# A change to a kernel

A Trainium2 kernel in Tile. Each change is traced through the code before it is run; then its result is given, and at the end why.

## The inputs

From the reference program:

~~~python
D_MODEL = 2048
BATCH = 1
SEQ = 256
DEPTH = 1
HEAD_DIM = 64
N_MIXERS = 4
HEADS_PER_MIXER = 8
GROUP_WIDTH = HEADS_PER_MIXER * HEAD_DIM
MIX_WIDTH = N_MIXERS * GROUP_WIDTH
N_HEADS_TOTAL = N_MIXERS * HEADS_PER_MIXER
SCALE = HEAD_DIM ** -0.5
REL_BUCKETS = 32
REL_MAX_DIST = 2048
DILATED_CONFIGS = ((128, 1), (512, 4), (2048, 16))
SWA_WINDOW = 128
SWA_KV_HEADS = 2
MOBA_BLOCK = 256
MOBA_TOPK = 3
NSA_KV_HEADS = 2
NSA_CMP_BLOCK = 32
NSA_CMP_STRIDE = 16
NSA_CMP_HIDDEN = 128
NSA_SLC_BLOCK = 64
NSA_SLC_TOPN = 16
NSA_WINDOW = 512
BAND_BLOCK = 128
QUERY_CHUNK = 64
N_EXPERTS = 16
N_EXPERT_GROUPS = 4
TOPK_GROUPS = 1
TOPK_EXPERTS = 2
D_EXPERT = 512
NORM_EPS = 1e-6
NEG_INF = -1e30
KV_B = SWA_KV_HEADS * HEAD_DIM
KV_D = NSA_KV_HEADS * HEAD_DIM
IN_COLS = sum(IN_SIZES)
kernel_name = "hybrid_parallel_heads_moe"
_drawn_inputs = setup_inputs
def setup_inputs(seed: int = 0) -> dict:
    key = jax.random.key(seed)
    ks = jax.random.split(key, 24)
    f32 = jnp.float32
    def nrm(k, shape, sc):
        return jax.random.normal(k, shape, f32) * sc
    D, E, F = D_MODEL, N_EXPERTS, D_EXPERT
    cin = NSA_CMP_BLOCK * HEAD_DIM
    return {
        "x": nrm(ks[0], (BATCH, SEQ, D), 1.0),
        "c": nrm(ks[1], (BATCH, D), 1.0),
        "rel_bias": nrm(ks[2], (REL_BUCKETS, N_HEADS_TOTAL), 0.5),
        "router_w": nrm(ks[3], (D, E), D ** -0.5),
        "router_bias": nrm(ks[4], (E,), 0.01),
        "norm1_g": 1.0 + nrm(ks[5], (DEPTH, D), 0.02),
        "norm2_g": 1.0 + nrm(ks[6], (DEPTH, D), 0.02),
        "ada_w": nrm(ks[7], (DEPTH, D, 6 * D), 0.3 * D ** -0.5),
        "ada_b": nrm(ks[8], (DEPTH, 6 * D), 0.02),
        "w_in": nrm(ks[9], (DEPTH, D, IN_COLS), D ** -0.5),
        "nsa_pe_k": nrm(ks[10], (DEPTH, NSA_CMP_BLOCK, HEAD_DIM), 0.5),
        "nsa_pe_v": nrm(ks[11], (DEPTH, NSA_CMP_BLOCK, HEAD_DIM), 0.5),
        "nsa_cmp_w1_k": nrm(ks[12], (DEPTH, cin, NSA_CMP_HIDDEN), cin ** -0.5),
        "nsa_cmp_w2_k": nrm(ks[13], (DEPTH, NSA_CMP_HIDDEN, HEAD_DIM), NSA_CMP_HIDDEN ** -0.5),
        "nsa_cmp_w1_v": nrm(ks[14], (DEPTH, cin, NSA_CMP_HIDDEN), cin ** -0.5),
        "nsa_cmp_w2_v": nrm(ks[15], (DEPTH, NSA_CMP_HIDDEN, HEAD_DIM), NSA_CMP_HIDDEN ** -0.5),
        "sinks": nrm(ks[16], (DEPTH, HEADS_PER_MIXER), 0.5),
        "mix_norm_g": 1.0 + nrm(ks[17], (DEPTH, N_MIXERS, GROUP_WIDTH), 0.02),
        "w_out": nrm(ks[18], (DEPTH, MIX_WIDTH, D), MIX_WIDTH ** -0.5),
        "exp_w_gate": nrm(ks[19], (DEPTH, E, D, F), D ** -0.5),
        "exp_w_up": nrm(ks[20], (DEPTH, E, D, F), D ** -0.5),
        "exp_w_down": nrm(ks[21], (DEPTH, E, F, D), F ** -0.5),
        "final_g": 1.0 + nrm(ks[22], (D,), 0.02),
    }
def setup_inputs(seed=0):
    import zlib
    import numpy as np
    out = dict(_drawn_inputs(seed))
    spreads = {}
    factors = {'norm1_g': 8.0,
     'norm2_g': 5.009,
     'nsa_pe_k': 5.829,
     'nsa_cmp_w2_k': 2.691,
     'sinks': 35.458,
     'mix_norm_g': 8.0,
     'final_g': 8.109}
    for name, (base, spread) in spreads.items():
        noise = np.random.default_rng([zlib.crc32(name.encode()), seed]).standard_normal(out[name].shape)
        drawn = base * np.exp(spread * noise) if base else spread * noise
        out[name] = __import__('jax').numpy.asarray(drawn.astype(out[name].dtype))
    for name, factor in factors.items():
        out[name] = (out[name] * factor).astype(out[name].dtype)
    return out
~~~

## The kernel

This version passes the check below. Parts that the changes do not touch are left out, as marked.

~~~python
import math
from contextlib import ExitStack
import ml_dtypes
import numpy as np
import concourse.bass as bass
import concourse.tile as tile
from concourse import mybir
from concourse._compat import with_exitstack
F32 = mybir.dt.float32
F32R = mybir.dt.float32r
BF = mybir.dt.bfloat16
I32 = mybir.dt.int32
AF = mybir.ActivationFunctionType
OP = mybir.AluOpType
AX = mybir.AxisListType
PSUM = bass.MemoryType.PSUM
D = 2048
S = 256
KC = D // 128
NE = 16
NP = NE // 2
F = 512
CAP = 64
VEC = {(n, b) for n in ("sc2", "g2") for b in range(4)}
TAIL = [("g2", b) for b in range(4)]
NEG = -1e30
EPS = 1e-6
TINY = float(np.finfo(np.float32).tiny)
MIX = {"A": 0, "B": 1, "C": 2, "D": 3}
# ... lines 30 to 36 stand in the diff
    dist = np.maximum(d, 0)
    with np.errstate(divide="ignore"):
        large = 16 + (np.log(np.maximum(dist, 1).astype(np.float32) / np.float32(16))
                      / np.float32(math.log(2048 / 16)) * np.float32(16)).astype(np.int32)
    bucket = np.where(dist < 16, dist, np.minimum(large, 31))
    onehot = ((np.arange(32)[:, None] == bucket[None, :]) & (d >= 0)[None, :]).astype(np.float32)
    count = ((d >= 0) & (d <= 128)).astype(int) + ((d >= 0) & (d % 4 == 0) & (d <= 512)) \
        + ((d >= 0) & (d % 16 == 0) & (d <= 2048))
    rows = [count == 0, (d < 0) | (d > 127), d < 0] + [count == 2] * 3 + [count == 3] * 3
    line = np.concatenate([onehot] * 3 + [np.stack(rows).astype(np.float32)]).astype(bf)
    extra = np.zeros((9, 32), np.float32)
    extra[0, 0:8] = NEG
    extra[1, 8:16] = NEG
# ... lines 50 to 58 left out
    ident = np.eye(128, dtype=np.float32)
# ... lines 60 to 69 left out
    iota = np.broadcast_to(np.arange(64, dtype=np.float32), (128, 64))
    consts = np.concatenate(
        [ident, upper, selm, sel24, ok.reshape(128, 32), cadd.reshape(128, 32), iota], axis=1)
    return {"k_line": line, "k_extra": extra, "k_const": np.ascontiguousarray(consts.astype(np.float32))}
class Slot:
    def __init__(self, pool, tag, parts, bufs):
        self.pool, self.tag, self.parts, self.bufs = pool, tag, parts, bufs
        self.given = self.done = 0
    def take(self, name):
        if self.given == 0:
            self.tile = self.pool.tile([128, UNIT * self.parts], F32, name=name, tag=self.tag, bufs=self.bufs)
        part = self.tile[:, UNIT * self.given:UNIT * self.given + UNIT]
        self.given += 1
        return part
class Stream:
    def __init__(self, nc, units, limit):
        self.nc, self.units, self.pos, self.limit = nc, units, 0, limit
        self.free, self.live = [], {}
    def add_slots(self, pool, names, parts=1, bufs=None):
        self.free += [s for n in names for s in [Slot(pool, n, parts, bufs)] for _ in range(parts)]
        self.pump()
    def pump(self):
        while self.free and self.pos < len(self.units):
            key, load = self.units[self.pos]
            if self.pos == self.limit:
                self.free = [s for s in self.free if s.parts == 1]
                self.limit = -1
                continue
            if key is None:
                load()
                self.pos += 1
                continue
            slot = self.free.pop(0)
            t = slot.take("u" + "".join(c for c in str(key) if c.isalnum()))
# ... lines 104 to 109 stand in the diff
        slot = self.live.pop(key)[1]
        slot.done += 1
        if slot.done == slot.parts:
            slot.given = slot.done = 0
            if slot.parts == 1 or self.limit >= 0:
                self.free += [slot] * slot.parts
        self.pump()
@with_exitstack
def hybrid_trunk_kernel(
    ctx: ExitStack, tc: tile.TileContext,
    x, ada_w, ada_b, w_in, w1k, w1v, w_out, exp_w_gate, exp_w_up, exp_w_down, final_g,
    pack_rows, pack_rows2, pack_cols, k_line, k_extra, k_const, out,
):
    nc = tc.nc
    V, A, P, G = nc.vector, nc.scalar, nc.tensor, nc.gpsimd
    mm = nc.tensor.matmul
# ... lines 126 to 130 left out
    def ada_units(col, key, n, kn):
        def mk(u):
            return lambda t: nc.sync.dma_start(
                t.rearrange("p (k n) -> p k n", k=kn), adaT[:, kn * u:kn * u + kn, col:col + n])
        return [((key, u), mk(u)) for u in range(KC // kn)]
    wtiles = [("D", "q", 0, 3840), ("D", "q", 1, 4096), ("D", "kdc", 0, 4352), ("D", "ks", 0, 4608),
              ("D", "kw", 0, 4864), ("D", "g", 0, 5120)]
# ... lines 138 to 141 left out
    def win_units(i):
        m, kind, j, col = wtiles[i]
        if kind == "g":
            return [((("w", i), 0), lambda t: nc.sync.dma_start(
                t[:, 0:384].rearrange("p (k n) -> p k n", k=KC), winT[:, :, col:col + 24]))]
        def mk(u):
            return lambda t: nc.sync.dma_start(
                t.rearrange("p (k n) -> p k n", k=4), winT[:, 4 * u:4 * u + 4, col:col + 256])
# ... lines 150 to 157 left out
    def pair_units(p):
# ... lines 159 to 164 left out
        return [((("gu", p), k, g), mkg(k, g)) for k in range(KC) for g in range(2)] \
            + [((("dn", p, n), f), mkd(n, f)) for n in range(4) for f in range(4)]
# ... lines 167 to 179 left out
    units = []
    for j in range(8):
        units += ada_tile(("sc1", j))
        if j == 0:
            units += [(None, lambda t=t: nc.sync.dma_start(xt[:, t, :], x[0, 128 * t:128 * t + 128, :])) for t in range(2)]
        units += [early_unit(2 * j)] + ada_tile(("sh1", j)) + [early_unit(2 * j + 1)]
        if NEARLY > 4 and j % 2:
            units.append(win_units(4)[j // 2])
    nphase0 = len(units)
# ... lines 189 to 198 left out
    for n, key in enumerate(wkeys):
        if n in (0, 2):
            order += [("w1", "kv"[n // 2], u) for u in range(2)]
        order.append(("w",) + key)
        while fi < len(akeys) and fi * (len(wkeys) - 1) < (n + 1) * len(akeys):
            order.append(("a",) + akeys[fi])
            fi += 1
    order += [("a",) + k for k in akeys[fi:]]
    for it in order:
        if it[0] == "w":
            units.append(win_units(it[1][1])[it[2]])
        elif it[0] == "w1":
            units.append(w1_units(it[1], {"k": w1k, "v": w1v}[it[1]])[it[2]])
        else:
            units.append(ada_block(it[1])[it[2]])
    order2, fi = [], 0
    akeys2 = [(k, u) for k in tail for u in range(8)]
    for i in range(32):
        order2.append(("o", i // 8, i % 8))
        while fi < len(akeys2) and fi * 31 < (i + 1) * len(akeys2):
            order2.append(("a",) + akeys2[fi])
            fi += 1
    order2 += [("a",) + k for k in akeys2[fi:]]
    for it in order2:
        units.append(wout_units(it[1])[it[2]] if it[0] == "o" else ada_block(it[1])[it[2]])
    for p in range(NP):
        units += pair_units(p)
    stream = Stream(nc, units, nphase0)
    const = ctx.enter_context(tc.tile_pool(name="const", bufs=1, side="left"))
# ... lines 228 to 230 left out
    attp = attn_ctx.enter_context(tc.tile_pool(name="attp", bufs=1, side="left", reuse_waits="tile"))
    h_ctx = ctx.enter_context(ExitStack())
    hp = h_ctx.enter_context(tc.tile_pool(name="hp", bufs=1, side="right", reuse_waits="tile"))
    def ps(tag, shape, name=None, dt=F32):
        return psum.tile(shape, dt, name=name or tag, tag=tag, bufs={"mm": 2, "S": 2, "PT": 2}.get(tag, 1))
    xt = const.tile([128, 2, D], F32, name="xt")
    rows = attp.tile([128, 128], F32, name="rows", tag="sq", bufs=2)
    nc.sync.dma_start(rows, pack_rows)
    ident = const.tile([128, 128], F32, name="ident")
    nc.sync.dma_start(ident, k_const[:, 0:128])
    kc = const.tile([128, 408], F32, name="kc")
# ... lines 242 to 246 left out
    pkc = const.tile([128, 280], F32, name="pkc")
# ... lines 248 to 251 left out
    A.dma_start(tabs[96:105, :], k_extra)
    stream.add_slots(ring1, [f"r{i}" for i in range(RING)])
    stream.add_slots(attp, ["qk", "qk"], 2, 2)
    ident = ident[:]
    upper, selm, sel24 = kc[:, 0:128], kc[:, 128:256], kc[:, 256:280]
    cok = kc[:, 280:312].rearrange("p (t n) -> p t n", t=2)
    cadd = kc[:, 312:344].rearrange("p (t n) -> p t n", t=2)
    iota = kc[:, 344:408]
    w2s = {"k": pk[:, 0:64], "v": pk[:, 64:128]}
    tab3 = pk[0:96, 128:160]
    rows2 = pk2[:]
    sink, rbias = pkc[:, 0:8], pkc[:, 8:24]
# ... lines 264 to 270 stand in the diff
        s = small([128, n], f"rs_s{n}")
        A.activation(s, v, AF.Sqrt)
        if not newton:
            V.reciprocal(dst, s)
            return
        r = small([128, n], f"rs_r{n}")
        V.reciprocal(r, s)
        t = small([128, n], f"rs_t{n}")
        V.tensor_tensor(t, r, r, OP.mult)
        V.tensor_tensor(t, t, v, OP.mult)
        V.tensor_scalar(t, t, -0.5, 1.5, OP.mult, OP.add)
        V.tensor_tensor(dst, r, t, OP.mult)
    rT = const.tile([128, 128], F32, name="rT")
    pt = ps("ada", [128, 128])
    P.transpose(pt, rows[:], ident)
    V.tensor_copy(rT, pt)
    cT = const.tile([128, 16], F32, name="cT")
    A.activation(cT, pt[:, 0:16], AF.Silu)
    abT, g1n = rT[:, 16:112], rT[:, 112:128]
    cB = const.tile([128, 16, 32], F32, name="cB")
    V.tensor_copy(cB, cT[:].unsqueeze(2).broadcast_to([128, 16, 32]))
    for o in (16, 64):
        V.tensor_scalar(abT[:, o:o + 16], abT[:, o:o + 16], 1.0, None, OP.add)
    gT = const.tile([128, 64], F32, name="gT")
    pt = ps("ada", [128, 64])
    P.transpose(pt, rows2, ident[0:64, 0:64])
# ... lines 297 to 303 left out
    V.tensor_tensor(r1, tab3, t1[:], OP.subtract)
    V.tensor_copy(t2, r1)
    V.tensor_tensor(r1, r1[:], t2[:], OP.subtract)
# ... lines 307 to 309 left out
    ssx = const.tile([128, 8], F32, name="ssx")
    vx = const.tile([128, 2], F32, name="vx")
    rx = const.tile([128, 2], F32, name="rx")
    rxb = attp.tile([128, 256], F32, name="rxb", tag="rb", bufs=1)
    xT = attp.tile([128, KC, 256], F32, name="xT", tag="oT")
    def norm1():
        for t in range(2):
            for q in range(4):
                junk = ps("S", [128, 512], name="junk")
                A.activation(junk, xt[:, t, 512 * q:512 * q + 512], AF.Square, accum_out=ssx[:, 4 * t + q:4 * t + q + 1])
        V.tensor_reduce(vx, ssx[:].rearrange("p (t q) -> p t q", t=2), AX.X, OP.add)
        V.tensor_scalar(vx, vx, 1.0 / D, EPS, OP.mult, OP.add)
        rsqrt(rx, vx[:], 2)
        pt = ps("pv", [128, 256])
        for t in range(2):
            dg = small([128, 128], "dg", bufs=2)
            V.tensor_scalar(dg, ident, rx[:, t:t + 1], None, OP.mult)
            mm(pt[:, 128 * t:128 * t + 128], ones[:], dg[:], start=True, stop=True)
        V.tensor_copy(rxb, pt)
    def ada_acc(key, us, acc, kn, width):
        if acc is None:
            acc = ps("ada", [128, width])
        for u in us:
            w = stream.get((key, u)).rearrange("p (k n) -> p k n", k=kn)
# ... lines 334 to 338 left out
        for u in us:
            stream.done((key, u))
# ... lines 341 to 343 left out
        A.copy(ev[:, 0:width], acc)
        return ev
    def ada_acc_v(key, u, acc):
        if acc is None:
            acc = small([128, 512], "ada_ev")
        w = stream.get((key, u)).rearrange("p (k n) -> p k n", k=2)
        for kk in range(2):
# ... lines 351 to 353 left out
            else:
                V.scalar_tensor_tensor(acc, w[:, kk, :], cT[:, k:k + 1], acc[:], OP.mult, OP.add)
        stream.done((key, u))
        return acc
    def ada_cols(ev, n, dst, off, gain=None, one=None, tag="PT"):
# ... lines 359 to 361 left out
        V.tensor_tensor(dst, pc[:], abT[:, off:off + n], OP.add)
        if gain is not None:
            V.tensor_tensor(dst, dst, gain, OP.mult)
    def spread(cols, dst):
        pr = ps("ada", [128, 4, 128], name="ada_r")
        for i in range(4):
            dg = small([128, 128], "dg", bufs=2)
            V.tensor_scalar(dg, ident, cols[:, i:i + 1], None, OP.mult)
            mm(pr[:, i, :], ones[:], dg[:], start=True, stop=True)
        A.copy(dst, pr[:].rearrange("p i n -> p (i n)"))
    A1 = const.tile([128, KC], F32, name="A1")
    B1 = const.tile([128, KC], F32, name="B1")
    A2 = const.tile([128, KC], F32, name="A2")
    B2 = const.tile([128, KC], F32, name="B2")
    g1c = const.tile([128, KC], F32, name="g1c")
    g2c = const.tile([128, KC], F32, name="g2c")
# ... lines 378 to 380 left out
    def bias_tiles(i):
        pb = ps("S", [128, 16, 32])
# ... lines 383 to 386 left out
        (A.copy if i % 2 else V.tensor_copy)(o, pb[:])
# ... lines 388 to 397 left out
    G.memset(zero, 0.0)
# ... lines 399 to 402 left out
    def halves(w, tag="whi", tag2="wlo", pool=None):
        hi = (pool or hp).tile([128, 1024], F32R, name="whi", tag=tag, bufs=2)
        A.copy(hi, w)
        lo = (pool or hp).tile([128, 1024], F32R, name="wlo", tag=tag2, bufs=2)
        V.tensor_tensor(lo, w, hi[:].bitcast(F32), OP.subtract)
        return hi[:], lo[:]
    early = [bank(tag) for tag in ("mm", "mm", "PT", "PT", "S")[:NEARLY]]
    esp = {}
    def early_split(k):
        esp[k] = halves(stream.get(("we", k)))
        stream.done(("we", k))
    def early_mms(k):
        hi, lo = esp.pop(k)
# ... lines 416 to 420 left out
    def early_split5(u):
        esp["5", u] = halves(stream.get((("w", 4), u)), "v", "v", attp)
        stream.done((("w", 4), u))
    def early_mms5(u):
        hi, lo = [a.rearrange("p (k n) -> p k n", k=4) for a in esp.pop(("5", u))]
# ... lines 426 to 430 left out
    def x_transposes(k):
        pt = ps("S", [128, 2, 256], name="xtr")
        for i in range(2):
            for t in range(2):
                P.transpose(pt[:, i, 128 * t:128 * t + 128], xt[:, t, 128 * (k + i):128 * (k + i) + 128], ident)
        V.tensor_tensor(xT[:, k:k + 2, :], pt[:], rxb[:].unsqueeze(1).broadcast_to([128, 2, 256]), OP.mult)
    def hidden(j):
        for k in (2 * j, 2 * j + 1):
            hs = attp.tile([128, 256], F32, name="hs", tag="hs", bufs=2)
            V.tensor_scalar(hs, xT[:, k, :], A1[:, k:k + 1], B1[:, k:k + 1], OP.mult, OP.add)
            A.copy(Hh[:, k, :], hs[:])
            V.tensor_tensor(Hl[:, k, :], hs[:], Hh[:, k, :].bitcast(F32), OP.subtract)
# ... lines 443 to 482 left out
    for i, (m, kind, j, col) in enumerate(wtiles):
        if i < NEARLY:
            continue
        if kind == "g":
            pieces.append((i, 0))
# ... lines 488 to 490 left out
    def split(n):
        key = (("w", pieces[n][0]), pieces[n][1])
        if wtiles[key[0][1]][1] != "g":
            split_out[n] = halves(stream.get(key))
            stream.done(key)
    acc_banks = {}
    def piece_mms(n):
        i, u = pieces[n]
        m, kind, j, col = wtiles[i]
        if kind == "g":
            w = stream.get((("w", i), 0))[:, 0:384].rearrange("p (k n) -> p k n", k=KC)
            o = ps("mm", [128, 256], name="gacc")
# ... lines 503 to 507 left out
            stream.done((("w", i), 0))
            gs = attp.tile([128, 256], F32, name="gs", tag="rb", bufs=1)
            G.memset(gs, 0.0)
# ... lines 511 to 517 left out
            qkv["D"]["g"] = gt
            return
        hv, lv = [a.rearrange("p (k n) -> p k n", k=4) for a in split_out.pop(n)]
        if u == 0:
            acc_banks[i] = bank("mm")
        for cc in range(2):
            o = acc_banks[i][:, cc, :]
            for kk in range(4):
                k = 4 * u + kk
                last = k == KC - 1 and cc == 1
                if kind == "v":
                    ts = slice(128 * cc, 128 * cc + 128)
# ... lines 530 to 536 left out
    def transposed_v(vT, dst):
        pv = ps("PT", [128, 2, 128], name="vtr")
        for t in range(2):
            P.transpose(pv[:, t, :], vT[:, 128 * t:128 * t + 128], ident)
        V.tensor_copy(dst, pv[:])
    def evac(i):
        m, kind, j, col = wtiles[i]
        b = acc_banks.pop(i) if i >= NEARLY else early[i]
        b = [b[:, cc, :] for cc in range(2)]
        q = qkv[m]
        if kind == "q":
            if j == 0:
                q["q"] = new(m, "q", [128, 4, 256])
            A.mul(q["q"][:, 2 * j, :], b[0], 0.125)
            A.mul(q["q"][:, 2 * j + 1, :], b[1], 0.125)
        elif kind == "k":
            if j == 0:
                q["k"] = new(m, "k", [128, 4, 256])
            A.copy(q["k"][:, 2 * j, :], b[0])
            A.copy(q["k"][:, 2 * j + 1, :], b[1])
        elif kind == "v":
            if j == 0:
                q["v"] = new(m, "v", [128, 2, 512])
            A.copy(q["v"][:, 0, 256 * j:256 * j + 256], b[0])
            A.copy(q["v"][:, 1, 256 * j:256 * j + 256], b[1])
        elif kind == "kdc":
            for nm, bb in (("k", b[0]), ("v", b[1])):
                q["c" + nm] = attp.tile([128, 256], F32, name="dc" + nm, tag="dc" + nm)
                (A.copy if nm == "k" else V.tensor_copy)(q["c" + nm], bb)
        else:
# ... lines 567 to 570 left out
            for v in range(2):
                for o in range(2):
                    (A.copy if o == v else V.tensor_copy)(
# ... lines 574 to 578 left out
    def compress():
        q = qkv["D"]
        for nm in "kv":
# ... lines 582 to 584 left out
            for g in range(2):
                for par in range(2):
                    mm(z[64 * par:64 * par + 64, g, :], ident[:, 64 * g:64 * g + 64], src[:, par, :],
                       start=True, stop=True)
            for g in range(2):
                zv = z[:, g, :].rearrange("p (m b) -> p b m", b=8)
                for a in range(2):
                    V.tensor_tensor(blk[:, 8 * a:8 * a + 8, g, :], zv[:, :, a:a + 15],
                                    peT[nm][:, 8 * a:8 * a + 8].unsqueeze(2).broadcast_to([128, 8, 15]), OP.add)
            yield
            hid = ps("pv", [128, 30], name="hid")
            for u in range(2):
                w1 = stream.get(("w1" + nm, u)).rearrange("p (c h) -> p c h", c=8)
# ... lines 598 to 600 left out
                stream.done(("w1" + nm, u))
# ... lines 602 to 604 left out
            if nm == "k":
# ... lines 606 to 609 left out
                G.memset(q["kc"], 0.0)
                for o in range(2):
                    V.tensor_copy(q["kc"][64 * o:64 * o + 64, :, o, :], kp[64 * o:64 * o + 64])
            else:
# ... lines 614 to 619 left out
                G.memset(vc, 0.0)
# ... lines 621 to 624 left out
    def cmp_probs():
        q = qkv["D"]
        sc = ps("S", [128, 2, 4, 32], name="scmp")
# ... lines 628 to 633 left out
        G.memset(pc, 0.0)
        pv = pc[:, :, :, 0:15]
        bc = lambda ap: ap[:, :, 0:15].unsqueeze(2).broadcast_to([128, 2, 8, 15])
        for t in range(2):
            V.tensor_tensor(pv[:, t].rearrange("p (m v) n -> p m v n", v=2),
                            sc[:, t, :, 0:30].rearrange("p m (v n) -> p m v n", v=2),
                            cadd[:, t:t + 1, 0:15].unsqueeze(1).broadcast_to([128, 4, 2, 15]), OP.add)
        st = attp.tile([128, 2, 8], F32, name="cst")
        V.tensor_reduce(st, pv, AX.X, OP.max)
        for t in range(2):
            V.tensor_tensor(pv[:, t], pv[:, t], st[:, t].unsqueeze(2).broadcast_to([128, 8, 15]), OP.subtract)
        yield
        for t in range(2):
            A.activation(pv[:, t], pv[:, t], AF.Exp)
            V.tensor_tensor(pv[:, t], pv[:, t], cok[:, t:t + 1, 0:15].broadcast_to([128, 8, 15]), OP.mult)
        V.tensor_reduce(st, pv, AX.X, OP.add)
        V.tensor_scalar(st, st, TINY, None, OP.max)
        V.reciprocal(st, st)
        V.tensor_tensor(st, st, q["g"][:, :, :, 0], OP.mult)
        for t in range(2):
            V.tensor_tensor(pv[:, t], pv[:, t], st[:, t].unsqueeze(2).broadcast_to([128, 8, 15]), OP.mult)
# ... lines 655 to 657 left out
        for g in range(2):
            for t in range(2):
                P.transpose(pp[:, g, 128 * t:128 * t + 128],
                            pc[:, t, 4 * g:4 * g + 4, :].rearrange("p h n -> p (h n)"), ident)
# ... lines 662 to 664 left out
    def attention(m):
# ... lines 666 to 668 left out
        if m == "D":
            yield from comp
            yield from cmp_probs()
        items = [(t, var) for t in range(4) for var in ((1, 2) if m == "D" else (0,))]
# ... lines 673 to 685 left out
        def scores(n):
            t, var = items[n]
            for v in range(2):
                sp = ps("S", [128, 384])
# ... lines 690 to 697 left out
                V.tensor_tensor_reduce(out=pr[:, 0:128], in0=sp[:, 0:128], in1=Th[:, 128:256], scale=1.0, scalar=-3e38,
                                       op0=OP.add, op1=OP.max, accum_out=mx[:, 0:1])
                V.tensor_tensor_reduce(out=pr[:, 128:384], in0=sp[:, 128:384], in1=Th, scale=1.0, scalar=-3e38,
                                       op0=OP.add, op1=OP.max, accum_out=mx[:, 1:2])
# ... lines 702 to 713 left out
        def normalise(n):
            t, var = items[n]
            for v in range(2):
                pr, den, es = probs[n, v]
                if es is not None:
                    V.tensor_tensor(den, den[:], es[:], OP.add)
                V.reciprocal(den, den)
                if m == "D":
# ... lines 722 to 724 left out
        def transp(n):
            for v in range(2):
                pr = probs.pop((n, v))[0]
                pp = ps("PT", [128, 384])
                for b in range(3):
                    P.transpose(pp[:, 128 * b:128 * b + 128], pr[:, 128 * b:128 * b + 128], ident)
                sb = attp.tile([128, 384], F32, name="probT", tag="probT", bufs=4)
                A.copy(sb, pp[:])
                PTs[n, v] = sb
        def values(n):
# ... lines 735 to 741 left out
            pT = [PTs.pop((n, v)) for v in range(2)]
            for v in range(2):
                if m == "D" and first:
                    h = head(t, v)
                    mm(oh[v], q["vc"][:, h // 4, h % 4, :], q["pcT"][:, h // 4, :], start=True, stop=False)
            for v in range(2):
                mm(oh[v], vtile(t, var, v, 0), pT[v][:, 0:256], start=first and m != "D", stop=False)
            for v in range(2):
                mm(oh[v][:, 128:256], vtile(t, var, v, 1), pT[v][:, 256:384], start=False, stop=last)
            if last:
                o = opv.pop(t)
                s = attp.tile([128, 256], F32, name="sq", tag="sq", bufs=2)
                A.activation(s, o[:], AF.Square)
                A.copy(oT[:, 4 * mi + t, :], o[:])
                sq[t] = s
        ssum = attp.tile([128, 256], F32, name="ssum", tag="dck", bufs=1)
        def sums(t):
            if t == 1:
                V.tensor_tensor(ssum, sq[0][:], sq[1][:], OP.add)
            elif t > 1:
                V.tensor_tensor(ssum, ssum[:], sq[t][:], OP.add)
# ... lines 763 to 777 left out
        mm(pb[:], ones[:], ssum[:], start=True, stop=True)
        V.tensor_scalar(ssum, pb[:], 1.0 / 512, EPS, OP.mult, OP.add)
# ... lines 780 to 791 left out
    def step(r):
        credit[0] += r
        while credit[0] >= 1:
            credit[0] -= 1
            while side and next(side[0], "end") == "end":
                side.pop(0)
    acc_of = {}
    def ada_finish(key, ev, one):
        nm, b = key
        d = slice(4 * b, 4 * b + 4)
        if nm == "sc2":
            ada_cols(ev, 4, A2[:, d], 64 + 4 * b, g2n[:, d], one=one and ones[:, 0:1])
        elif nm == "sh2":
            ada_cols(ev, 4, B2[:, d], 48 + 4 * b, one=one and ones[:, 0:1])
        else:
            ada_cols(ev, 4, (g1c if nm == "g1" else g2c)[:, d], (32 if nm == "g1" else 80) + 4 * b, one=one and ones[:, 0:1])
    late_cols = []
    def ada_item(key, u):
# ... lines 810 to 814 left out
        if u == 7:
            late_cols.append(lambda: ada_finish(key, acc_of.pop(key), vec or None))
# ... lines 817 to 821 left out
    for it in order:
        if it[0] == "w":
            i, u = pieces[pn]
            m = wtiles[i][0]
            for n in (pn, pn + 1):
                if n < len(pieces) and n not in split_out and (("w", pieces[n][0]), pieces[n][1]) in stream.live:
                    split(n)
            while late_cols:
                late_cols.pop(0)()
# ... lines 831 to 833 left out
            step({"D": 0, "C": 1.5, "A": 0.8, "B": 1.3}[m])
            if pn == len(pieces) or wtiles[pieces[pn][0]][0] != m:
                side.append(attention(m))
        elif it[0] == "a":
            ada_item(it[1], it[2])
    while late_cols:
        late_cols.pop(0)()
    h_ctx.close()
    op_ctx = ctx.enter_context(ExitStack())
    ohl = op_ctx.enter_context(tc.tile_pool(name="ohl", bufs=1, side="right", reuse_waits="tile"))
    Oh = ohl.tile([128, KC, 256], F32R, name="Oh")
    Ol = ohl.tile([128, KC, 256], F32R, name="Ol")
    def osplit(m):
        for t in range(4):
            ci = 4 * MIX[m] + t
            A.copy(Oh[:, ci, :], oT[:, ci, :])
            V.tensor_tensor(Ol[:, ci, :], oT[:, ci, :], Oh[:, ci, :].bitcast(F32), OP.subtract)
    while len(side) > 1:
        step(1)
# ... lines 853 to 867 stand in the diff
        G.memset(wr32, 0.0)
        V.tensor_tensor(wr32[:, :, 0:16], wr, A2[:].unsqueeze(2).broadcast_to([128, KC, 16]), OP.mult)
        wb = op.tile([128, KC, 16], F32, name="wb")
        V.tensor_tensor(wb, wr, B2[:].unsqueeze(2).broadcast_to([128, KC, 16]), OP.mult)
        wbs = op.tile([128, 16], F32, name="wbs")
        V.tensor_reduce(wbs, wb[:].rearrange("p k e -> p e k"), AX.X, OP.add)
        rt = ps("pv", [128, 256], name="rt")
    def router_part(n):
        for kk in range(0, 4, 2):
            px = ps("PT", [128, 2, 256])
            for i in range(2):
                k = 4 * n + kk + i
                for t in range(2):
                    P.transpose(px[:, i, 128 * t:128 * t + 128], xt[:, t, 128 * k:128 * k + 128], ident)
            xs = op.tile([128, 2, 256], F32, name="x1T", tag="x1T", bufs=2)
            A.copy(xs, px[:])
            for i in range(2):
                k = 4 * n + kk + i
                j = k % 4
                mm(rt[32 * j:32 * j + 32, :], wr32[:, k, :], xs[:, i, :], start=k < 4, stop=k >= 12,
# ... lines 888 to 892 left out
    for it in order2:
# ... lines 894 to 898 left out
        while late_cols:
            late_cols.pop(0)()
        if i == 6:
            attention_done()
        for ii in (i, i + 1):
            if ii < len(opieces) and ii not in osp and (("o", opieces[ii][0]), opieces[ii][1]) in stream.live:
                key = (("o", opieces[ii][0]), opieces[ii][1])
                osp[ii] = halves(stream.get(key), "whi2", "wlo2", ohl)
                stream.done(key)
        if u == 0:
            banks[n] = [ps("S" if n % 2 else "mm", [128, 512], name="oacc") for _ in range(2)]
        hi, lo = [a.rearrange("p (k n) -> p k n", k=2) for a in osp[i]]
        for kk in range(2):
            ci = 4 * MIX["DCAB"[u // 2]] + 2 * (u % 2) + kk
            for t in range(2):
                three(banks[n][t][:], hi[:, kk, :], lo[:, kk, :], Oh[:, ci, 128 * t:128 * t + 128],
                      Ol[:, ci, 128 * t:128 * t + 128], u == 0 and kk == 0, u == 7 and kk == 1, False)
# ... lines 916 to 923 stand in the diff
                V.tensor_tensor(xt[:, t, cs], xt[:, t, cs], tm[:], OP.add)
                jk = ps("ada", [128, 512], name="jk")
# ... lines 926 to 931 stand in the diff
    v1 = const.tile([128, 2], F32, name="v1")
    V.tensor_reduce(v1, ss1[:], AX.X, OP.add)
    V.tensor_scalar(v1, v1, 1.0 / D, EPS, OP.mult, OP.add)
    rs1 = const.tile([128, 2], F32, name="rs1")
    rsqrt(rs1, v1[:], 2)
    rts = op.tile([128, 256], F32, name="rts")
    V.tensor_copy(rts, rt[:])
    bb = ps("ada", [128, 16], name="bb")
    mm(bb[:], ones[:], wbs[:], start=True, stop=True)
    bsb = op.tile([128, 16], F32, name="bsb")
    V.tensor_copy(bsb, bb[:])
    lg = ps("ada", [128, 2, 16], name="lg")
# ... lines 944 to 949 left out
    for t in range(2):
        V.scalar_tensor_tensor(logit[:, t], lg[:, t], rs1[:, t:t + 1], bsb[:], OP.mult, OP.add)
# ... lines 952 to 954 left out
    V.tensor_tensor(score, aff[:], rbias.unsqueeze(1).broadcast_to(z3), OP.add)
    s4 = score[:].rearrange("p t (g i) -> p t g i", g=4)
    pr6 = rt_("pr6", [128, 2, 4, 6])
    for t in range(2):
        V.tensor_tensor(pr6[:, t, :, 0:3], s4[:, t, :, 0:3], s4[:, t, :, 1:4], OP.add)
        V.tensor_tensor(pr6[:, t, :, 3:5], s4[:, t, :, 0:2], s4[:, t, :, 2:4], OP.add)
        V.tensor_tensor(pr6[:, t, :, 5:6], s4[:, t, :, 0:1], s4[:, t, :, 3:4], OP.add)
    gs4 = rt_("gs4", [128, 2, 4])
    V.tensor_reduce(gs4, pr6[:], AX.X, OP.max)
    def first_max(vals, n, tag):
# ... lines 965 to 967 left out
        V.tensor_tensor(key, vals, mxv[:].unsqueeze(2).broadcast_to([128, 2, n]), OP.is_ge)
        V.scalar_tensor_tensor(key, key[:], -100.0, iota[:, 0:n].unsqueeze(1).broadcast_to([128, 2, n]), OP.mult, OP.add)
        V.tensor_reduce(mxv, key[:], AX.X, OP.min)
        V.tensor_tensor(key, key[:], mxv[:].unsqueeze(2).broadcast_to([128, 2, n]), OP.is_equal)
# ... lines 972 to 974 left out
    V.tensor_scalar(gneg, gsel[:], 1e30, -1e30, OP.mult, OP.add)
    msc = rt_("msc")
    for t in range(2):
        V.tensor_tensor(msc[:, t].rearrange("p (g i) -> p g i", g=4), s4[:, t],
                        gneg[:, t].unsqueeze(2).broadcast_to([128, 4, 4]), OP.add)
    oh1 = first_max(msc[:], 16, "a")
    V.scalar_tensor_tensor(msc, oh1[:], -3e30, msc[:], OP.mult, OP.add)
    oh2 = first_max(msc[:], 16, "b")
    sel = rt_("sel")
    V.tensor_tensor(sel, oh1[:], oh2[:], OP.add)
# ... lines 985 to 987 left out
    V.tensor_reduce(cs_, comb[:], AX.X, OP.add)
    V.reciprocal(cs_, cs_)
    comb2 = const.tile([128, 2, 16], F32, name="comb2")
    V.tensor_tensor(comb2, comb[:], cs_[:].unsqueeze(2).broadcast_to(z3), OP.mult)
    rk = ps("ada", [128, 3, 16], name="rk")
    mm(rk[:, 0, :], upper, sel[:, 0, :], start=True, stop=True)
    mm(rk[:, 1, :], ones[:], sel[:, 0, :], start=True, stop=False)
    mm(rk[:, 1, :], upper, sel[:, 1, :], start=False, stop=True)
    posm = const.tile([128, 2, 16], F32, name="posm")
    V.tensor_scalar(posm, rk[:, 0:2], 1.0, None, OP.add)
    V.tensor_tensor(posm, posm[:], sel[:], OP.mult)
    V.tensor_scalar(posm, posm[:], -1.0, None, OP.add)
    for t in range(2):
        mm(rk[:, 2, :], ones[:], sel[:, t, :], start=t == 0, stop=t == 1)
    most = const.tile([128, 1], F32, name="most")
    V.tensor_reduce(most, rk[:, 2, :], AX.X, OP.max)
    full = const.tile([128, 1], I32, name="full")
    V.tensor_scalar(full, most, float(CAP), None, OP.is_gt)
# ... lines 1006 to 1013 stand in the diff
        V.tensor_tensor(rest, rest[:], comb2[:], OP.mult)
        some = nc.values_load(full[0:1, 0:1], min_val=0, max_val=1)
        with tc.If(some > 0):
            with tc.For_i(0, NE, 1) as e:
                one = bass.ds(e, 1)
                for t in range(2):
                    col = small([128, 1], "wcol")
                    V.tensor_copy(col, rest[:, t, one])
                    dg = small([128, 128], "dg", bufs=2)
                    V.tensor_scalar(dg, ident, rs1[:, t:t + 1], None, OP.mult)
                    hT = ep.tile([128, KC, 128], F32, name="hTo", tag="xg", bufs=1)
                    for k0 in range(0, KC, 4):
                        pg = ps("pv", [128, 4, 128], name="pgo")
                        for i in range(4):
                            mm(pg[:, i, :], xt[:, t, 128 * (k0 + i):128 * (k0 + i) + 128], dg[:], start=True, stop=True)
                        for i in range(4):
                            k = k0 + i
                            A.activation(hT[:, k, :], pg[:, i, :], AF.Identity, bias=B2[:, k:k + 1], scale=A2[:, k:k + 1])
# ... lines 1032 to 1043 stand in the diff
                        P.transpose(hpT[:, f, :], he[:, 128 * f:128 * f + 128], ident)
                    heT = ep.tile([128, 4, 128], F32, name="heTo", tag="heT", bufs=1)
                    V.tensor_copy(heT, hpT[:])
                    for n in range(4):
# ... lines 1048 to 1058 stand in the diff
        oh = ep.tile([128, 2, 2, CAP], F32, name="oh", tag="oh", bufs=2)
        for t in range(2):
            V.tensor_tensor(oh[:, t], iota.unsqueeze(1).broadcast_to([128, 2, CAP]),
                            posm[:, t, 2 * p:2 * p + 2].unsqueeze(2).broadcast_to([128, 2, CAP]), OP.is_equal)
        ohs = ep.tile([128, 2, 2 * CAP], F32, name="ohs", tag="ohs", bufs=2)
        for t in range(2):
            V.tensor_scalar(ohs[:, t], oh[:, t].rearrange("p e s -> p (e s)"), rs1[:, t:t + 1], None, OP.mult)
        sp = ps("ada", [128, 256], name="sp")
        for t in range(2):
            P.transpose(sp[:, 128 * t:128 * t + 128], oh[:, t].rearrange("p e s -> p (e s)"), ident)
        M = ep.tile([128, 256], F32R, name="M", tag="M", bufs=2)
        V.tensor_copy(M, sp[:])
        wp = ps("ada", [128, 2], name="wp")
        for t in range(2):
            mm(wp[:], oh[:, t].rearrange("p e s -> p (e s)"), comb2[:, t, 2 * p:2 * p + 2], start=t == 0, stop=t == 1)
        wsl = ep.tile([128, 1], F32, name="wsl", tag="wsl", bufs=2)
        for e in range(2):
            V.tensor_copy(wsl[64 * e:64 * e + 64], wp[64 * e:64 * e + 64, e:e + 1])
        st[p] = dict(ohs=ohs, M=M, w=wsl)
    def gather(p):
        ohs = st[p]["ohs"]
        xg = ep.tile([128, KC, 128], F32, name="xg", tag="xg", bufs=1)
        for k0 in range(0, KC, 4):
            pg = ps("pv" if k0 % 8 else "ada", [128, 4, 128], name="pg")
            for i in range(4):
                k = k0 + i
                for t in range(2):
                    mm(pg[:, i, :], xt[:, t, 128 * k:128 * k + 128], ohs[:, t, :], start=t == 0, stop=t == 1)
            for i in range(4):
                k = k0 + i
                if i % 2:
                    A.activation(xg[:, k, :], pg[:, i, :], AF.Identity, bias=B2[:, k:k + 1], scale=A2[:, k:k + 1])
                else:
                    V.tensor_scalar(xg[:, k, :], pg[:, i, :], A2[:, k:k + 1], B2[:, k:k + 1], OP.mult, OP.add)
            yield
        st[p]["xg"] = xg
    slots(0)
    overflow()
    run(gather(0))
    ssy = const.tile([128, 2, 4], F32, name="ssy")
    for p in range(NP):
        xg = st[p]["xg"]
# ... lines 1101 to 1106 stand in the diff
                for e in range(2):
                    mm(o[64 * e:64 * e + 64, :], xg[:, k, 64 * e:64 * e + 64], w[:, e, :],
                       start=k == 0, stop=k == KC - 1)
                stream.done(key)
        sg = ep.tile([128, F], F32, name="sg", tag="sg", bufs=1)
# ... lines 1112 to 1120 stand in the diff
        hpT = ps("ada", [128, 4, 128], name="hpT")
        for f in range(4):
            P.transpose(hpT[:, f, :], he[:, 128 * f:128 * f + 128], ident)
        heT = ep.tile([128, 4, 128], F32, name="heT", tag="heT", bufs=1)
        V.tensor_copy(heT, hpT[:])
        def scatter(n, yh, yl):
            for t in range(2):
                o = ps("PT", [128, 512], name="sco")
                ts = slice(128 * t, 128 * t + 128)
                mm(o[:], st[p]["M"][:, ts], yh[:], start=True, stop=False)
                mm(o[:], st[p]["M"][:, ts], yl[:], start=False, stop=True)
                cs = slice(512 * n, 512 * n + 512)
                V.tensor_tensor(y[:, t, cs], y[:, t, cs], o[:], OP.add)
# ... lines 1134 to 1139 stand in the diff
            for f in range(4):
                key = (("dn", p, n), f)
                w = stream.get(key).rearrange("p (e n) -> p e n", e=2)
                for e in range(2):
                    mm(dn[64 * e:64 * e + 64, :], heT[:, f, 64 * e:64 * e + 64], w[:, e, :],
                       start=f == 0, stop=f == 3)
                stream.done(key)
# ... lines 1147 to 1176 stand in the diff
    got = {n: np.ascontiguousarray(inputs[n]) for n in _INS}
    flat = lambda n: np.asarray(inputs[n]).reshape(-1, 128)
    got["pack_rows"] = np.concatenate([flat("c"), flat("ada_b"), flat("norm1_g")])
    got["pack_rows2"] = np.concatenate([flat("norm2_g"), flat("mix_norm_g"), flat("nsa_pe_k"), flat("nsa_pe_v")])
    tab3 = np.zeros((128, 32), np.float32)
    tab3[:96] = np.tile(np.asarray(inputs["rel_bias"]), (3, 1))
    wr = np.asarray(inputs["router_w"]).reshape(KC, 128, NE).transpose(1, 0, 2).reshape(128, KC * NE)
    got["pack_cols"] = np.ascontiguousarray(np.concatenate(
        [np.asarray(inputs["nsa_cmp_w2_k"])[0], np.asarray(inputs["nsa_cmp_w2_v"])[0], tab3,
         np.broadcast_to(np.asarray(inputs["sinks"])[0], (128, 8)),
         np.broadcast_to(np.asarray(inputs["router_bias"]), (128, NE)), wr], axis=1))
    got.update(shape_constants())
    return got
def kernel(**inputs):
# ... lines 1191 to 1194 left out
    for name, a in arrays_of(inputs).items():
        arrays[f"in_{name}_dram"] = a
        args.append(nc.dram_tensor(f"in_{name}_dram", a.shape, mybir.dt.from_np(a.dtype), kind="ExternalInput").ap())
    args.append(nc.dram_tensor("out_0_dram", (1, S, D), F32, kind="ExternalOutput").ap())
# ... lines 1199 to 1202 left out
~~~

## The check

Each version is built for the chip and then run in the instruction-level simulator with its race detector on. The run must end, and the outputs must be finite and agree with the reference within bounds. A version can fail by a data race, a semaphore race, a deadlock, NaN or inf, wrong values, a read of memory that it has not written, or a refusal by the build. The simulator fills memory that was never written with NaN and refuses most reads of bytes that still belong to an earlier tile. Tile gives a tile its slot at its first write; tiles of one tag take their slots in the order in which the code first writes them, while other ready work may be reordered; a deadlock over slots is found when the kernel is built.

## Change 1, to the kernel above

~~~diff
--- before.py
+++ after.py
@@ -30,7 +30,8 @@
 UNIT = 1024
 NEARLY = 5
 RING = 7
-LATE = 19
+LATE = 21
+EXTRA = 5
 def shape_constants():
     bf = ml_dtypes.bfloat16
     d = np.arange(383) - 127
@@ -104,6 +105,9 @@
             load(t)
             self.live[key] = (t, slot)
             self.pos += 1
+    def spare(self, name):
+        assert self.pos == len(self.units)
+        return self.free.pop(0).take(name)
     def get(self, key):
         return self.live[key][0]
     def done(self, key):
@@ -264,7 +268,8 @@
     wr = pkc[:, 24:280].rearrange("p (k e) -> p k e", k=KC)
     ones = const.tile([128, 128], F32, name="ones")
     V.memset(ones, 1.0)
-    ones1 = ones[0:1, :]
+    fg4 = const.tile([4, 512], F32, name="fg4")
+    A.dma_start(fg4, final_g.rearrange("(q n) -> q n", q=4))
     def small(shape, name, dt=F32, bufs=2):
         return const.tile(shape, dt, name=name, tag=name, bufs=bufs)
     def rsqrt(dst, v, n, newton=True):
@@ -853,15 +858,14 @@
     for m in "DCA":
         osplit(m)
     ss1 = const.tile([128, 2, 4], F32, name="ss1")
-    late = op = wr32 = wbs = rt = g2b = None
+    late = op = wr32 = wbs = rt = None
     def attention_done():
-        nonlocal late, op, wr32, wbs, rt, g2b
+        nonlocal late, op, wr32, wbs, rt
         while side:
             step(1)
         osplit("B")
         attn_ctx.close()
         late = ctx.enter_context(tc.tile_pool(name="late", bufs=1, side="left", reuse_waits="tile"))
-        g2b = late.tile([128, D], F32, name="g2b")
         stream.add_slots(late, [f"s{i}" for i in range(LATE)])
         op = op_ctx.enter_context(tc.tile_pool(name="op", bufs=1, side="right", reuse_waits="tile"))
         wr32 = op.tile([128, KC, 32], F32, name="wr32")
@@ -916,8 +920,6 @@
         step(2)
         if u == 7:
             cs = slice(512 * n, 512 * n + 512)
-            g1b = op.tile([128, 512], F32, name="g1b", tag="g1b", bufs=2)
-            spread(g1c[:, 4 * n:4 * n + 4], g1b[:])
             for t in range(2):
                 tm = op.tile([128, 512], F32, name="tm", tag="tm", bufs=2)
                 V.tensor_tensor(tm, banks[n][t][:], g1b[:], OP.mult)
@@ -926,6 +928,9 @@
                 A.activation(jk, xt[:, t, cs], AF.Square, accum_out=ss1[:, t, n:n + 1])
         if u == 1 and n:
             router_part(n - 1)
+        if u == 6:
+            g1b = op.tile([128, 512], F32, name="g1b", tag="g1b", bufs=2)
+            spread(g1c[:, 4 * n:4 * n + 4], g1b[:])
     router_part(3)
     while late_cols:
         late_cols.pop(0)()
@@ -1006,8 +1011,8 @@
     op_ctx.close()
     ep = ctx.enter_context(tc.tile_pool(name="ep", bufs=1, side="right", reuse_waits="tile"))
     y = ep.tile([128, 2, D], F32, name="y")
-    for t in range(2):
-        G.tensor_copy(y[:, t, :], xt[:, t, :])
+    G.memset(y, 0.0)
+    stream.add_slots(ep, [f"e{i}" for i in range(EXTRA)])
     def overflow():
         rest = const.tile([128, 2, 16], F32, name="rest")
         V.tensor_scalar(rest, posm[:], float(CAP), None, OP.is_ge)
@@ -1032,12 +1037,12 @@
                     acc = [ps("mm", [128, 512], name="acco") for _ in range(2)]
                     for k in range(KC):
                         for w_, o in ((exp_w_gate, acc[0]), (exp_w_up, acc[1])):
-                            w = ep.tile([128, 512], F32, name="wo", tag="yo", bufs=2)
+                            w = ep.tile([128, 512], F32, name="wo", tag="ohs", bufs=2)
                             nc.sync.dma_start(w[:].unsqueeze(1), w_[0, one, 128 * k:128 * k + 128, :].rearrange("e p f -> p e f"))
                             mm(o[:], hT[:, k, :], w[:], start=k == 0, stop=k == KC - 1)
                     sg = ep.tile([128, F], F32, name="sgo", tag="sg", bufs=1)
                     A.activation(sg, acc[0][:], AF.Silu)
-                    he = ep.tile([128, F], F32, name="heo", tag="yl", bufs=2)
+                    he = ep.tile([128, F], F32, name="heo", tag="he", bufs=1)
                     V.tensor_tensor(he, acc[1][:], sg[:], OP.mult)
                     hpT = ps("ada", [128, 4, 128], name="hpTo")
                     for f in range(4):
@@ -1048,11 +1053,11 @@
                         cs = slice(512 * n, 512 * n + 512)
                         dn = ps("S", [128, 512], name="dno")
                         for f in range(4):
-                            w = ep.tile([128, 512], F32, name="wo", tag="yo", bufs=2)
+                            w = ep.tile([128, 512], F32, name="wo", tag="ohs", bufs=2)
                             nc.sync.dma_start(w[:].unsqueeze(1), exp_w_down[0, one, 128 * f:128 * f + 128, cs].rearrange("e p f -> p e f"))
                             mm(dn[:], heT[:, f, :], w[:], start=f == 0, stop=f == 3)
-                        yo = ep.tile([128, 512], F32, name="yoo", tag="yh", bufs=2)
-                        V.scalar_tensor_tensor(yo, dn[:], col[:, 0:1], g2b[:, cs], OP.mult, OP.mult)
+                        yo = ep.tile([128, 512], F32, name="yoo", tag="yl", bufs=2)
+                        V.tensor_scalar(yo, dn[:], col[:, 0:1], None, OP.mult)
                         V.tensor_tensor(y[:, t, cs], y[:, t, cs], yo[:], OP.add)
     st = {}
     def slots(p):
@@ -1101,6 +1106,23 @@
         gp = ps("mm", [128, 512], name="gatep")
         up = ps("mm", [128, 512], name="upp")
         for k in range(KC):
+            if p == NP - 1 and k == 12:
+                g2r, fgr = [], []
+                for h in range(2):
+                    g2r.append(stream.spare(f"g2r{h}"))
+                    for b in range(2):
+                        spread(g2c[:, 8 * h + 4 * b:8 * h + 4 * b + 4], g2r[h][:, 512 * b:512 * b + 512])
+                    for t in range(2):
+                        cs = slice(1024 * h, 1024 * h + 1024)
+                        V.tensor_tensor(y[:, t, cs], y[:, t, cs], g2r[h], OP.mult)
+                        V.tensor_tensor(y[:, t, cs], y[:, t, cs], xt[:, t, cs], OP.add)
+                for h in range(2):
+                    fgr.append(stream.spare(f"fgr{h}"))
+                    for b in range(2):
+                        pf = ps("ada", [128, 512], name="pf")
+                        q = 2 * h + b
+                        mm(pf[:], ident[0:4, q:q + 1].broadcast_to([4, 128]), fg4[:], start=True, stop=True)
+                        A.copy(fgr[h][:, 512 * b:512 * b + 512], pf[:])
             for g, o in ((0, gp), (1, up)):
                 key = (("gu", p), k, g)
                 w = stream.get(key).rearrange("p (e f) -> p e f", e=2)
@@ -1112,9 +1134,6 @@
         A.activation(sg, gp[:], AF.Silu)
         he = ep.tile([128, F], F32, name="he", tag="he", bufs=1)
         V.tensor_tensor(he, up[:], sg[:], OP.mult)
-        if p == 0:
-            for b in range(4):
-                spread(g2c[:, 4 * b:4 * b + 4], g2b[:, 512 * b:512 * b + 512])
         if p + 1 < NP:
             slots(p + 1)
             run(gather(p + 1))
@@ -1134,6 +1153,7 @@
                 if p == NP - 1:
                     jk = ep.tile([128, 512], F32, name="jk2", tag="sg", bufs=1)
                     A.activation(jk, y[:, t, cs], AF.Square, accum_out=ssy[:, t, n:n + 1])
+                    V.tensor_tensor(y[:, t, cs], y[:, t, cs], fgr[n // 2][:, 512 * (n % 2):512 * (n % 2) + 512], OP.mult)
         pend = None
         for n in range(4):
             dn = ps("S", [128, 512], name="dn")
@@ -1147,30 +1167,33 @@
             if pend:
                 scatter(*pend)
             cs = slice(512 * n, 512 * n + 512)
-            yo = ep.tile([128, 512], F32, name="yo", tag="yo", bufs=2)
-            V.scalar_tensor_tensor(yo, dn[:], st[p]["w"][:], g2b[:, cs], OP.mult, OP.mult)
             yh = ep.tile([128, 512], F32R, name="yh", tag="yh", bufs=2)
-            A.copy(yh, yo[:])
             yl = ep.tile([128, 512], F32R, name="yl", tag="yl", bufs=2)
-            V.tensor_tensor(yl, yo[:], yh[:].bitcast(F32), OP.subtract)
+            wsl = st[p]["w"][:]
+            if p < NP - 1:
+                A.mul(yh, dn[:], wsl)
+                V.scalar_tensor_tensor(yl, dn[:], wsl, yh[:].bitcast(F32), OP.mult, OP.subtract)
+            else:
+                yo = ep.tile([128, 512], F32, name="yo", tag="he", bufs=1)
+                V.scalar_tensor_tensor(yo, dn[:], wsl, g2r[n // 2][:, 512 * (n % 2):512 * (n % 2) + 512], OP.mult, OP.mult)
+                A.copy(yh, yo[:])
+                V.tensor_tensor(yl, yo[:], yh[:].bitcast(F32), OP.subtract)
             pend = (n, yh, yl)
         scatter(*pend)
         st.pop(p)
-    fgb = ep.tile([128, D], F32, name="fgb", tag="xg", bufs=1)
-    for q in range(4):
-        fgr = ep.tile([1, 512], F32, name="fgr", tag="fgr", bufs=1)
-        G.dma_start(fgr, final_g[512 * q:512 * q + 512].unsqueeze(0))
-        pf = ps("S", [128, 512], name="pf")
-        mm(pf[:], ones1, fgr[:], start=True, stop=True)
-        A.copy(fgb[:, 512 * q:512 * q + 512], pf[:])
     vy = const.tile([128, 2], F32, name="vy")
     V.tensor_reduce(vy, ssy[:], AX.X, OP.add)
     V.tensor_scalar(vy, vy, 1.0 / D, EPS, OP.mult, OP.add)
     ry = const.tile([128, 2], F32, name="ry")
     rsqrt(ry, vy[:], 2)
     for t in range(2):
-        V.scalar_tensor_tensor(y[:, t, :], y[:, t, :], ry[:, t:t + 1], fgb[:], OP.mult, OP.mult)
-        (A if t else nc.sync).dma_start(out[0, 128 * t:128 * t + 128, :], y[:, t, :])
+        for h in range(2):
+            cs = slice(1024 * h, 1024 * h + 1024)
+            if t:
+                A.mul(y[:, t, cs], y[:, t, cs], ry[:, t:t + 1])
+            else:
+                V.tensor_scalar(y[:, t, cs], y[:, t, cs], ry[:, t:t + 1], None, OP.mult)
+            (A if t else nc.sync).dma_start(out[0, 128 * t:128 * t + 128, cs], y[:, t, cs])
 _INS = ['x', 'ada_w', 'ada_b', 'w_in', 'nsa_cmp_w1_k', 'nsa_cmp_w1_v', 'w_out',
         'exp_w_gate', 'exp_w_up', 'exp_w_down', 'final_g']
 def arrays_of(inputs):
~~~

### Trace

1. The hunks in order.
 - Constants: `LATE` 19 to 21, new `EXTRA = 5`.
 - `Stream.spare` pops a free slot after asserting that all units are issued.
 - `ones1` goes; `fg4` [4,512] F32 enters `const`, loaded on the ACT queue.
 - `g2b` [128,2048] leaves `late`.
 - `g1b`/`spread` move from u == 7 to u == 6.
 - `y` starts at 0 instead of `xt`; five `e{i}` slots join `ep`.
 - Overflow: `wo` moves to tag `ohs`, `heo` to `he`, `yoo` to `yl`, and g2 is dropped.
 - Pair 7, k == 12: four spares, g2 and final_g rows, `y = y*g2 + xt`.
 - The `spread` at p == 0 goes.
 - `scatter` multiplies by `fgr` after the Square in the last pair.
 - `yh`/`yl` come straight from `dn`, except in the last pair, where `yo` uses tag `he`.
 - The tail `fgb` goes; the output is scaled and stored in halves.

2. Does `assert self.pos == len(self.units)` hold? One-part slots number 7 + 21 + 5 = 33, as `pump` drops the two-part slots at the limit. At p = 7, k = 12, 24 of the 32 gate/up units are done; 8 + 16 = 24 remain. With 33 slots all 24 are live and 9 are free. Four spares fit. `done` resets `given` to 0, so `take` makes a fresh tile. Closed by the count.

3. Who writes `g2r` and `fgr` before the first read? `spread(..., g2r[h][:, 512*b:512*b+512])` with b = 0, 1 fills 1024 columns, then V reads them. `fgr[h]` is filled by two `A.copy` calls and read in `scatter` at n // 2 = 0 or 1. `g2c` columns 8h+4b..+4 give 0:4, 4:8, 8:12, 12:16, complete since the `late_cols` drain. Closed.

4. Is the `pf` matmul right? `ident[0:4, q:q+1].broadcast_to([4,128])` as stationary with K = 4 gives out[m,n] = sum over k of ident[k,q]*fg4[k,n] = fg4[q,n]. Both operands start at partition 0, and 512 fp32 columns fill one bank. The open `mm` groups gp and up lie in other banks than `ada`, so the start flag clears nothing of theirs, the zero region being one bank as the Trainium skill's PSUM page says.

5. The algebra. Pairs 0 to 6 and overflow add w*down to zeros; at k == 12 of pair 7 all earlier `scatter(*pend)` calls stand ahead in the code, so y*g2 + xt is x1 plus the gated part. Pair 7 then adds `dn*w*g2`. Square reads y before the `fgr` multiply, and Tile orders that write after the read. The final value is y*final_g*ry. Values agree.

6. The `yh`/`yl` split: `A.mul(yh, dn[:], wsl)` rounds to F32R, and `yl = dn*wsl - yh` has one PSUM input and one SBUF input. The ScalarE page allows a [128,1] scale operand; whether the `mul` wrapper takes one is not printed. This stays a small doubt.

7. Can tag `ohs` with bufs=2 deadlock? `slots(0)` writes `ohs` before `overflow()`, and `gather(0)` reads it afterwards, so one slot stays held. The `wo` tiles then cycle through the other: each is released by its matmul, and the next DMA takes it. Slots come from a free pool rather than a fixed rotation, so one free slot suffices. `heo` in `he` and `yoo` in `yl` meet no live tile. `yo` in `he` starts after the transposes have read `he`.

8. The u == 6 `g1b`: does the last block's gate exist? `late_cols` is drained at each piece and `g1c` belongs to the earlier order. It is written once per n with bufs=2 and read at u == 7. No hazard.

9. Space at the `ep` stage, in bytes per partition. The printed `ep` tiles:
 - y 16384; e slots 5*4096 = 20480; xg 8192
 - oh 2*1024 = 2048; ohs 2*2048 = 4096 (max of the tag); M 2048; wsl 64
 - sg, he, heT 6144; yh and yl 8192
 Sum 67648. `late` is 21*4096 = 86016 and `ring1` 7*4096 = 28672. Together 182336.

10. The printed `const` tiles: xt 16384, ident 512, kc 1632, pkc 1120, ones 512, fg4 2048 (four partitions still reserve the full width), rT 512, cT 64, cB 2048, gT 256, ssx/vx/rx 96, six columns of 64 = 384, dg 2*512 = 1024, ada_ev 2*2048 = 4096. Sum 30688. Small ones padded to 32: rs_s/r/t 192, ss1 32, v1 and rs1 64, comb2 128, posm 128, rest 128, most and full 64, wcol 64, ssy 32, vy and ry 64, which is 896. `const` is at least 31584, with hidden tiles uncounted.

11. Against the limit: the Trainium skill's SBUF page gives 224 KiB active less 16 KiB of descriptor scratch, about 208 KiB = 212992. The total 182336 + 31584 = 213920 exceeds it by 928 before any hidden tile.

12. Is the count consistent with the passing code? Its tightest stage is `late` + `ohl` + `op`. The left side was 19*4096 + 8192 = 86016, plus 28672 and const 29536 = 144224. The right side was Oh/Ol 32768, whi2/wlo2 16384, wr32 2048, wb 1024, g1b, tm, x1T 12288, rts 1024, wbs and bsb 128 = 65664. Total 209888 plus router tiles of over 1 KiB, about 211 KB: it fits under 212992 with little left.

13. The same stage after the change: `late` is unchanged (21*4096 = 86016), but `fg4` adds 2048, giving 211936 before the router tiles `logit`, `aff`, `score`, `pr6`, `gs4`, `msc`, `sel`, `comb`, `gsel` and the `first_max` keys, about 1 to 1.7 KiB. That stage also lands at or just over the limit, by its own route.

14. Ordering of the tail stores: each half is written by V or A and then stored; Tile puts the wait between them, and V and A touch disjoint `t`.

15. Weighing. Dataflow, slot counts, tags and algebra hold on the printed lines. The space sum does not: about 0.9 KiB over at `ep` with hidden tiles still to add. The uncertainty is the exact usable size, since the page says "about 208 KiB" and the build setup is left out. A space shortage would be met at the build, ahead of anything in the run, so the forecast is a refusal for lack of SBUF.

Verdict before the run: the build refuses it (chance of passing: 42 in 100).

### Result

The version was refused by the build.

~~~text
ValueError: Not enough space for pool "op" with 17.53125 kb per partition, max_allocated=0 in MemoryType.SB. There was 16.625 kb per partition left
  Pool allocated at kernel.py:870
  line 1223, in kernel: hybrid_trunk_kernel(tc, *args)
~~~

## Trying a fix

Step 13 found this stage. The message's pool "op" needs 17.53125 kb with 16.625 kb left, 928 bytes short. Step 11 adds the later `ep` shortage. Both stages hold `late`, so one slot fewer there returns 4096 bytes to each; lowering `EXTRA` would not help `op`.

~~~diff
--- before.py
+++ after.py
@@ -31,5 +31,5 @@
 NEARLY = 5
 RING = 7
-LATE = 21
+LATE = 20
 EXTRA = 5
 def shape_constants():
~~~

Pool `op` then has 20.625 kb against 17.53125. From the message, `ep` would have 66176 bytes against 67648 printed; with 4096 more it fits by 2624, if left-out tiles are small. One-part slots become 32: 24 live and 8 free at k == 12, enough for four spares. The risks left are hidden `ep` space and the wrapper `A.mul` with a pointer scale. Chance of passing: 83 in 100.

The patched version deadlocked.

~~~text
DeadlockException: Deadlock detected!
Tile oh_7722 (needed by I-7723, InstTensorTensor from kernel.py::1066) is waiting for a slot of tag 'oh' (without tag= or offset=, a tile's tag is its name) of pool 'ep' (bufs=2); all of that tag's slots are held by oh_7068, oh_7395.
Tile wo_6495 (needed by I-6439, BassTileConditionalBlock from kernel.py::1021) is waiting for a slot of tag 'ohs' of pool 'ep' (bufs=2); only 1 of that tag's slots is held (by ohs_6408), but this control-flow block can't start until as many are free as its body uses.
Tile udn000_6938 (needed by I-6939, InstDMACopy from kernel.py::167) is waiting for a slot of tag 's15' of pool 'late' (bufs=1); all of that tag's slots are held by ugu000_5899.
Tile udn001_6942 (needed by I-6943, InstDMACopy from kernel.py::167) is waiting for a slot of tag 's18' of pool 'late' (bufs=1); all of that tag's slots are held by ugu001_5905.
[cut]
~~~

### A second try, on top of the first

The first try closed its fault: both pools now place, and a hidden deadlock shows. The line on `wo_6495` is decisive: the block at 1021 needs as many free `ohs` slots as its body uses, and `ohs_6408` holds one of two. `slots(0)` wrote it, while its last reader is `gather(0)`, behind `overflow()` and likely behind the block over tag `xg`. Step 7's one free slot suffices only outside such a block. The `oh_7722` and `udn` waits look downstream; the message is cut. The change set this off by moving `wo` to `ohs`. One repair is to supply two slots empty at `overflow()`. Tag `yh` has them: same 2048 bytes, first used after it, and emptied by `yoo`'s move to `yl`. Both `wo` lines need it; apart from `y`, the block's other `ep` tags hold nothing yet.

~~~diff
--- before.py
+++ after.py
@@ -1038,5 +1038,5 @@
                     for k in range(KC):
                         for w_, o in ((exp_w_gate, acc[0]), (exp_w_up, acc[1])):
-                            w = ep.tile([128, 512], F32, name="wo", tag="ohs", bufs=2)
+                            w = ep.tile([128, 512], F32, name="wo", tag="yh", bufs=2)
                             nc.sync.dma_start(w[:].unsqueeze(1), w_[0, one, 128 * k:128 * k + 128, :].rearrange("e p f -> p e f"))
                             mm(o[:], hT[:, k, :], w[:], start=k == 0, stop=k == KC - 1)
@@ -1054,5 +1054,5 @@
                         dn = ps("S", [128, 512], name="dno")
                         for f in range(4):
-                            w = ep.tile([128, 512], F32, name="wo", tag="ohs", bufs=2)
+                            w = ep.tile([128, 512], F32, name="wo", tag="yh", bufs=2)
                             nc.sync.dma_start(w[:].unsqueeze(1), exp_w_down[0, one, 128 * f:128 * f + 128, cs].rearrange("e p f -> p e f"))
                             mm(dn[:], heT[:, f, :], w[:], start=f == 0, stop=f == 3)
~~~

The block then asks for two `yh`, two `yl` and one each of `xg`, `sg`, `he` and `heT`, all free before `gather(0)`, so it can start and `gather(0)` follows. Tag `ohs` shrinks to 1024 bytes a slot, so `ep` needs 2048 bytes less. What remains is a fault in pair 7 or the tail hidden behind the deadlock, such as a slot wait at the spares or the values. Chance of passing: 85 in 100.

The patched version passed the check.

The run confirms both repairs together for the check; the patched version was not run on a chip. The `wo` retag was not tested without `LATE = 20`. It cures the slot deadlock by giving the block two slots that nothing holds at `overflow()`. The first `yh` tiles of pair 0 then wait until the block has released those slots, as they did before the change, when `yoo` had that tag. The patch gives up one of the 21 `late` slots and keeps the rest of the change. The printed lines show no further place to mend.

## Why change 1 failed

Two faults stood in the version. The first is the pool limit that the message states, worked out from the tile sizes in the code. `LATE` at 21 spends exactly the 8192 bytes that `g2b` gave back, so `fg4` in the lifelong `const` is extra: 2048 bytes, since four partitions reserve the width on all 128. Without `fg4` the stage would have kept 1120 bytes to spare, which protected the kernel before the change. With `LATE = 20` it has 3168.

The second is a slot rule that the deadlock message states: a control-flow block starts only when as many slots of a tag are free as its body uses. A tile that is live across the block and that the block does not use takes its slot out of that count, even where the body could cycle through one. Before the change `wo` had tag `yo`, of which nothing was held at `overflow()`, so the block could start. The move to `yh` restores that and also leaves `ohs` at its own width.

On a chip. The build refuses this version, so no program exists and nothing reaches a chip.

The trace in hindsight. The forecast of a refusal was right. Step 13 holds the reported cause but called that stage only "at or just over the limit", and step 15 rested the verdict on `ep`, whereas the build stopped at `op`. The 928 bytes of step 11 equal the message's shortage by coincidence: they are a lower bound for `ep`, whose printed tiles are 1472 bytes over by the message's figures. That step left the hidden `const` tiles uncounted, as it says.

Step 7 drew the wrong conclusion. It saw that one `ohs` slot stays held, but "one free slot suffices" does not hold for a control-flow block, as the second run shows. So the tags did not hold as step 15 says. Step 13 estimated the router tiles, partly left out; the message implies 17952 − 16512 = 1440 bytes, inside its range. The patched version keeps `A.mul(yh, dn[:], wsl)` and passes, which settles the doubt of step 6 for the check.

To carry over. When a change trades a freed buffer for extra ring slots and also adds a tile to a lifelong pool, add up the bytes at every later pool opening, counting a tile on few partitions at its full width. When it moves a tile inside a control-flow block to another tag, check that as many slots of that tag can be free at the block's start as its body uses; each tile of the tag that is live across the block and that the block does not use takes one slot out of that count.
